# A change to a kernel

A Trainium2 kernel in raw Bass. Each change is traced through the code before it is run; then its result is given, and at the end why.

## The inputs

From the reference program:

~~~python
D_MODEL = 1024
BATCH = 1
SEQ = 512
DEPTH = 2
DEC_BATCH = 8
DEC_SEQ = 1
PAST_LEN = 2048
PAGE_SIZE = 128
D_SSM = D_MODEL // 2
SSM_GROUP = 16
N_GROUPS = D_SSM // SSM_GROUP
SSM_N = 64
N_HEADS = 8
HEAD_DIM = 64
D_ATT = N_HEADS * HEAD_DIM
IDX_HEADS = 8
IDX_DIM = 64
INDEX_TOPK = 256
Q_BLOCK = 32
IDX_SCALE = IDX_DIM ** -0.5 * IDX_HEADS ** -0.5
ATT_SCALE = HEAD_DIM ** -0.5
D_FF = 2816
EPS = 1e-6
IN_WIDTHS = (D_SSM, D_ATT, D_ATT, D_ATT, IDX_HEADS * IDX_DIM, IDX_DIM, IDX_HEADS, D_MODEL, D_MODEL)
IN_WIDTH = sum(IN_WIDTHS)
kernel_name = "hybrid_s5_dsa_macaron_decode_step"
_gather_rows = jax.vmap(lambda rows, ids: rows[ids])
~~~

The reference program's inputs, by name, type and shape:

~~~text
x_prompt: float32 [1, 512, 1024]
x_sample: float32 [8, 1, 1024]
cache_k: float32 [2, 160, 128, 8, 64]
cache_v: float32 [2, 160, 128, 8, 64]
cache_idx_k: float32 [2, 160, 128, 64]
state_ssm_re: float32 [2, 8, 32, 64]
state_ssm_im: float32 [2, 8, 32, 64]
page_table: int32 [8, 16]
c_prompt: float32 [1, 1024]
c_sample: float32 [8, 1024]
mod_w: float32 [2, 1024, 9216]
mod_b: float32 [2, 9216]
norm_pre: float32 [2, 3, 1024]
norm_post: float32 [2, 3, 1024]
ffn1_in: float32 [2, 1024, 5632]
ffn1_out: float32 [2, 2816, 1024]
w_in: float32 [2, 1024, 4680]
ssm_log_dt: float32 [2, 32]
ssm_a_re: float32 [2, 32, 64]
ssm_a_im: float32 [2, 32, 64]
ssm_b_re: float32 [2, 32, 64, 16]
ssm_b_im: float32 [2, 32, 64, 16]
ssm_c_re: float32 [2, 32, 16, 64]
ssm_c_im: float32 [2, 32, 16, 64]
ssm_d: float32 [2, 512]
glu_w: float32 [2, 512, 1024]
glu_v: float32 [2, 512, 1024]
w_branch_attn: float32 [2, 512, 1024]
w_out: float32 [2, 1024, 1024]
ffn2_in: float32 [2, 1024, 5632]
ffn2_out: float32 [2, 2816, 1024]
~~~

## The kernel

This version passes the check below. Parts that the changes do not touch are left out, as marked.

~~~python
import concourse.bass as bass
import concourse.mybir as mybir
import numpy as np
FP32 = mybir.dt.float32
FP32R = mybir.dt.float32r
BF16 = mybir.dt.bfloat16
I32 = mybir.dt.int32
ALU = mybir.AluOpType
ACT = mybir.ActivationFunctionType
AX = mybir.AxisListType
P = 128
EPS = 1e-6
BIG = 1e30
CAUSAL_FILL = -3.0e38
TAKEN = -3.3e38
class Chain:
    def __init__(self, eng, sem):
        self.eng, self.sem, self.n, self.off = eng, sem, 0, None
    def __call__(self, ins):
        ins.then_inc(self.sem, 1)
        self.n += 1
        return ins
    def wait(self, back=0):
        self.eng.wait_ge(self.sem, self.n - back if self.off is None else self.off + (self.n - back))
    def step(self, ins):
        self(ins)
        self.wait()
    def rolled(self, trips, per, body, first=0):
        n0 = self.n
        if trips - first > 1:
            with self.eng.Fori(first, trips - 1) as i:
                self.off = (i - first) * per if first else i * per
                body(i)
                assert self.n == n0 + per, (self.n - n0, per)
            self.off = None
            self.n = n0 + (trips - 1 - first) * per
        n1 = self.n
        body(trips - 1)
        assert self.n == n1 + per, (self.n - n1, per)
class Chunk:
    def __init__(self, base, shift, elems, before, in_place=False):
        self.before = before
        self.slot, self.shift, self.elems, self.base, self.in_place = base % 4, shift, elems, base, in_place
    def number(self, plus=0):
        return self.base + plus if self.shift is None else self.shift + (self.base + plus)
    def arrivals(self):
        n = 16 * (self.base // 4 + 1) + self.before
        return n if self.shift is None else self.shift * 4 + n
def build(nc, io, dims):
    (L, T, DEC, DM, DFF, DSSM, GC, NG, NS, H, HD, IH, IDX, PAST, PAGE, NPHYS, TOPK_P, TOPK_S) = dims
    KD = DM // P
    TOK = T + DEC
    HALF = TOK // 2
    TT = T // P
    NC = 1 + DEC
    FT = DFF // P
    FH = [(FT // 4 + 1) * 2, FT - (FT // 4 + 1) * 2]
    NPG = PAST // PAGE
    GP = NG // 2
    DA = H * HD
    HPAD = TOK
    W_U, W_Q, W_V, W_QI = 0, DSSM, DSSM + 2 * DA, DSSM + 3 * DA
    W_KI = W_QI + IH * IDX
    KIW = IDX + IH
    W_GA = W_KI + KIW
# ... lines 66 to 72 stand in the diff
        def __init__(self, phase, trips, first_tile, group=None, of_layer=0, mods_before=0, opening='stage', rate=1):
            self.phase, self.trips, self.first_tile, self.opening = phase, trips, first_tile, opening
            self.group, self.of_layer, self.mods_before, self.rate = group, of_layer, mods_before, rate
    def gate_phases(l):
# ... lines 77 to 84 stand in the diff
            ffn1 = ([Gates('f1i0', 1, 0), Gates('f1j0', n0 - 1, 2, ahead, l, mods, 'after plain')],
                    [Gates('f1i1', left, 0, ahead + n0 - 1, l, mods + n0 - 1),
                     Gates('f1j1', n1 - left, 2 * left, opening='after mods')])
        if l < L - 1:
            mods = FIRST_BESIDE + l * GROUPS
            ffn2 = ([Gates('f2i0', 1, 0), Gates('f2j0', n0 - 1, 2, 0, l + 1, mods, 'after plain')],
                    [Gates('f2i1', n1, 0, n0 - 1, l + 1, mods + n0 - 1)])
        else:
            ffn2 = ([Gates('f2i0', n0, 0)], [Gates('f2i1', n1, 0)])
        return {1: ffn1, 2: ffn2}
    def mods_added(l):
        return 1 + FIRST_BESIDE + l * GROUPS
    OUT_PAIRS = (1, 0, 2, 3)
    def in_phases(segments):
        return [(s.phase, 4 * s.trips, BLK, 2 * s.trips, 2 * s.trips) for s in segments]
    plans = []
    c = a = d = 0
    for l in range(L):
        phases, evicts_a, evicts_d = {}, {}, {}
        segments = gate_phases(l)
        for name, chunks, elems, ea, ed in (
                [('mod', 0, BLK, MOD_PAIRS, MOD_PAIRS)] * (l == 0) +
                in_phases(segments[1][0]) + [('f1o0', 16, FH[0] // 2 * P, 8, 0)] +
                in_phases(segments[1][1]) + [('f1o1', 16, FH[1] // 2 * P, 0, 8),
                ('qi', 4, BLK, 4, 0), ('ki', 1, KD * KIW, 1, 0), ('u', 4, BLK, 4, 0), ('gates', 16, BLK, 16, 0),
                ('qk', 8, BLK, 8, 0), ('v', 4, BLK, 5, 0),
                ('glu', 16, 4 * P, 0, 0), ('br', 8, 4 * P, 0, 8), ('wo', 8, BLK, 8, 0)] +
                in_phases(segments[2][0]) + [('f2o0', 16, FH[0] // 2 * P, 8, 0)] +
                in_phases(segments[2][1]) + [('f2o1', 16, FH[1] // 2 * P, 0, 8)]):
            phases[name] = (c, chunks, elems)
            evicts_a[name], evicts_d[name] = a, d
            c, a, d = c + chunks, a + ea, d + ed
        plans.append((phases, evicts_a, evicts_d, segments))
    CHUNKS = c
    q_hold = nc.dram_tensor("q_hold", (DEC, DA), FP32, kind="Internal").ap()
    x_hold = nc.dram_tensor("x_hold", (P, KD * TOK), FP32, kind="Internal").ap()
    sizes = [e for plan in plans for (_, n, e) in plan[0].values() for _ in range(n)]
    def in_place(base):
        return any(plan[0]['qi'][0] <= base < plan[0]['f2i0'][0] for plan in plans)
    def sb(name, shape, dt=FP32):
        return nc.alloc_sbuf_tensor(name, shape, dt)
    x_at = (nc.sbuf_base + 31) // 32 * 32
    if x_at > nc.sbuf_base:
        nc.alloc_sbuf_tensor("align", [P, x_at - nc.sbuf_base], mybir.dt.uint8)
    xT = sb("xT", [P, KD, TOK])
    h_at = (nc.sbuf_base + 31) // 32 * 32
    h_hi = nc.alloc_sbuf_tensor("h_hi", [P, KD, HPAD], FP32R)
    l_at = (nc.sbuf_base + 31) // 32 * 32
    h_lo = nc.alloc_sbuf_tensor("h_lo", [P, KD, HPAD], FP32R)
    modT = sb("modT", [P, 72, NC])
    vecT = sb("vecT", [P, 124])
    preA = sb("preA", [P, 3, KD, NC])
    postG = sb("postG", [P, 3, KD, NC])
    c_st = sb("c_st", [P, 4, P], FP32R)
    c32 = sb("c32", [P, KD, 32])
    ident = sb("ident", [P, P])
    ones = sb("ones", [P, P])
    halves_sel = sb("halves_sel", [P, 2 * NC])
    samesample = sb("samesample", [P, P])
    before = sb("before", [P, P])
    steps = sb("steps", [P, P])
    pT_at = (nc.sbuf_base + 31) // 32 * 32
    pT = sb("pT", [P, 2, T])
    spread = sb("spread", [DEC, P])
    owner = sb("owner", [P, DEC])
    lastpage = sb("lastpage", [P, 1])
    parity = sb("parity", [P, 2])
    ident32 = sb("ident32", [P, 2 * GC])
    r_s = sb("r_s", [P, DEC])
    R_s = sb("R_s", [P, DEC])
    small = sb("small", [P, DEC])
    std = sb("std", [P, TT + 1])
    r_tok = sb("r_tok", [P, TT + 1])
    R_tok = sb("R_tok", [P, TT + 1])
    t_tok = sb("t_tok", [P, TT + 1])
    ssq = sb("ssq", [P, TT + 1])
    hs = sb("hs", [P, 3, KD, DEC])
    eps = sb("eps", [P, 1])
    pages = sb("pages", [P, 2], I32)
    pagef = sb("pagef", [P, 2])
# ... lines 165 to 553 left out
    def split_here(phase, i):
        return not (phase in ('f1i0', 'f2i0') and type(i) is int and i == 0)
# ... lines 556 to 566 left out
    def layer(l):
# ... lines 568 to 575 left out
        def chunk(name, j, i=0, stride=0):
            base = phases[name][0] + j
            if type(i) is int:
# ... lines 579 to 581 left out
        def rows_of(name, k0, nk, col, width, lds=lds):
            return W[name][lds, k0 * P if type(k0) is int else 0:(k0 + nk) * P if type(k0) is int else nk * P,
# ... lines 584 to 588 left out
        class parts:
            def sync(sp):
# ... lines 591 to 605 left out
                def mod_load(s, i, m, j):
                    sp.wait_ge(mod_used, i * (4 * s.rate) + (OPENED + 4 * (s.mods_before + m) + j - 3))
                    sp.dma_start(mod_stage[j][:].rearrange("p (k n) -> p k n", k=2),
                                 rows_of('mod_w', 2 * j, 2, i * (512 * s.rate) + (s.group + m) * 512, 512, bass.ds(s.of_layer, 1)))\
                        .then_inc(mod_full[j], 16)
                def ffn_in(s, name, f0):
                    phase = s.phase
                    def pair(i):
                        for j in range(4):
                            load(chunk(phase, j, i, 4),
                                 rows_of(name, 0, KD, (j % 2) * DFF + (f0 + s.first_tile + i * 2 + j // 2) * P, P))
                            if s.group is not None:
                                if type(i) is int and i == j == 0 and phase in ('f1j0', 'f2j0'):
                                    sp.wait_ge(h_lo_ready, (N + (1 if phase == 'f1j0' else 3)) * KD)
                                if s.rate == 1:
# ... lines 621 to 624 left out
                        if type(i) is int and i == 0 and phase == 'f2j0':
# ... lines 626 to 744 left out
            def scalar(act):
# ... lines 746 to 789 left out
                if l == 0:
                    for g in range(MOD_PAIRS):
                        mod_pair(g)
                    split(chunk('f1i0', 0))
                    split(chunk('f1i0', 1))
# ... lines 795 to 809 left out
                def ffn_in(s):
                    phase = s.phase
                    ea, ed = evicts_a[phase], evicts_d[phase]
                    def body(i):
                        for m in range(2):
# ... lines 815 to 824 left out
                            if s.group is not None and (m == 1 or s.rate == 2):
                                n = m if s.rate == 2 else 0
                                act.wait_ge(mod_used, i * (4 * s.rate) + (OPENED + 4 * (s.mods_before + n) + 4))
                                act.wait_ge(rows_turned, i * s.rate + (MOD_PAIRS + s.mods_before + n))
                                nc.scalar.activation(modrow[:], PS[:, 3, 0, 0:256], ACT.Copy).then_inc(rows_copied, 1)
                        if type(i) is int and i == 0 and phase == 'f2j0':
# ... lines 831 to 858 left out
                if l == 0:
                    split(chunk('f1i0', 2))
                    y_std(0)
                else:
                    y_std(N)
                    split(chunk('f1i0', 2))
# ... lines 865 to 1131 left out
            def tensor(pe):
# ... lines 1133 to 1137 left out
                def mod_rows(s, i, m, j):
                    pe.wait_ge(mod_full[j], i * (16 * s.rate) + 16 * (OPENED // OPEN + s.mods_before + m + 1))
# ... lines 1140 to 1241 left out
                def ffn_in(s, j=None):
# ... lines 1243 to 1245 left out
                    if s.opening != 'after plain':
                        pe.wait_ge(ev_d, ed)
                    def turn_beside(i, m=0):
                        pe.wait_ge(mod_added, i * s.rate + (s.mods_before + m))
                        if i is s.trips:
                            kept_running(PS[:, 3, 1, :], 3)
                        pe.wait_ge(rows_copied, i * s.rate + (s.mods_before + m))
# ... lines 1253 to 1255 left out
                    def body(i, h_waits=None):
                        if h_waits is not None:
                            tiles_together((0, 1, 2), [chunk(phase, q, i, 4) for q in range(3)], (h_hi, h_lo), h_waits)
                        for m in range(2):
                            for gu in range(2):
# ... lines 1261 to 1265 left out
                                elif m == gu == 0 and beside:
                                    if not (type(i) is int and i == 0):
                                        pe.wait_ge(ev_d, i * 2 + ed)
                                    pair = 0
                                else:
# ... lines 1271 to 1273 left out
                                    if pair == 3 and type(i) is int and s.opening == 'after mods':
# ... lines 1275 to 1277 left out
                                if m == gu == 0 and type(i) is int:
                                    evicted(phase)
                                if gu == 0 and beside and (m and s.rate == 2 or not m and not (type(i) is int and i == 0)):
                                    turn_beside(i, m)
                                if gu == 1 and beside and (m or s.rate == 2):
                                    for j in range(4):
                                        mod_rows(s, i, m if s.rate == 2 else 0, j)
                    if j is not None:
                        pe.wait_ge(hs_ready, j + 1)
                    def trip(i):
                        body(i, KD * j if j is not None and type(i) is int else None)
                        if type(i) is int and phase == 'f2j0':
# ... lines 1290 to 1294 left out
                def ffn_out(phase, n, adds, mods):
# ... lines 1296 to 1299 left out
                    with pe.Fori(0, 2) as i:
                        for u in range(4):
                            if u:
                                evicted(phase)
                            if u == 2 and mods is not None:
                                pe.wait_ge(mod_added, mods + 1)
# ... lines 1306 to 1308 left out
                def ffn(which, j):
                    for half in range(2):
                        for s in segments[which][half]:
                            ffn_in(s, j if s.phase in ('f1i0', 'f2i0') else None)
# ... lines 1313 to 1320 left out
                else:
                    evicted('f1i0')
# ... lines 1323 to 1709 left out
            def vector(dve):
# ... lines 1711 to 1736 left out
                if l == 0:
                    for g in range(MOD_PAIRS):
                        pair_added(g)
                    split(chunk('f1i0', 0))
                    split(chunk('f1i0', 1))
                    dve.wait_ge(ev_d, MOD_PAIRS)
                    dve.sem_inc(mod_added, 1)
                    scales(0, post=False)
                def clear_sum():
                    own.step(nc.vector.memset(ssum[:], 0.0))
                def add_square(n):
                    dve.wait_ge(sq_ready, n + 1)
                    if n:
                        dve.wait_ge(sq_added, n)
                    nc.vector.tensor_tensor(ssum[:], ssum[:], sq[:, n % 2, :], ALU.add).then_inc(sq_added, 1)
                def clear_gated_sums(acc):
                    own.step(nc.vector.memset(acc[:], 0.0))
                def gated_sums(j, m, acc):
                    n = j * KD + m
                    dst, x, y = tmpn[:, m % 2], xT[:, m], yT[:, m]
                    own(nc.vector.scalar_tensor_tensor(dst[:, 0:T], y[:, 0:T], postG[:, j % 3, m, 0:1], x[:, 0:T], ALU.mult, ALU.mult))
                    own.step(nc.vector.tensor_tensor(small[:], y[:, T:TOK], postG[:, j % 3, m, 1:NC], ALU.mult))
                    own(nc.vector.tensor_tensor(dst[:, T:TOK], small[:], x[:, T:TOK], ALU.mult))
                    own(nc.vector.tensor_tensor(hf[:, m % 2, T:TOK], small[:], small[:], ALU.mult))
                    if m < KD - 1:
                        add_square(n + KD)
                    own.wait()
                    if n:
                        dve.wait_ge(xg_added, n)
                    nc.vector.tensor_tensor(acc[:, 0], acc[:, 0], dst, ALU.add).then_inc(xg_added, 1)
                    if n:
                        dve.wait_ge(gsq_added, n)
                    dve.wait_ge(gsq_ready, n + 1)
                    nc.vector.tensor_tensor(acc[:, 1], acc[:, 1], hf[:, m % 2], ALU.add).then_inc(gsq_added, 1)
                r_wide, R_wide = PS[:, 3, 0, :], PS[:, 3, 1, :]
                def y_roots(n):
                    dve.wait_ge(std_ready, 2 * n)
                    nc.vector.reciprocal(r_tok[:], std[:]).then_inc(root_ready, 1)
                def x_roots(j):
                    dve.wait_ge(root_ready, 2 * j + 2)
                    dve.wait_ge(sums_ready, j + 2)
                    xg, gg = PS[:, 0, 1, 0:TT + 1], PS[:, 1, 0, 0:TT + 1]
                    own.step(nc.vector.tensor_tensor(t_tok[:], r_tok[:], gg, ALU.mult))
                    own.step(nc.vector.scalar_tensor_tensor(t_tok[:], xg, 2.0, t_tok[:], ALU.mult, ALU.add))
                    own.step(nc.vector.tensor_tensor(t_tok[:], t_tok[:], r_tok[:], ALU.mult))
                    nc.vector.scalar_tensor_tensor(ssq[:], t_tok[:], 1.0 / DM, ssq[:], ALU.mult, ALU.add).then_inc(ssq_ready, 1)
                    dve.wait_ge(std_ready, 2 * j + 3)
                    nc.vector.reciprocal(R_tok[:], std[:]).then_inc(root_ready, 1)
                def stepped(j, k):
                    own.step(nc.vector.scalar_tensor_tensor(tmpn[:, k % 2, 0:T], yT[:, k, 0:T], postG[:, j % 3, k, 0:1],
                                                            r_wide, ALU.mult, ALU.mult))
                    nc.vector.tensor_tensor(xT[:, k, 0:T], xT[:, k, 0:T], tmpn[:, k % 2, 0:T], ALU.add).then_inc(x_ready, 1)
                def normed(j, k):
                    n = j * KD + k
                    if j:
                        dve.wait_ge(x_ready, n - KD + 1)
                    if n >= 2:
                        dve.wait_ge(h_hi_ready, n - 1)
                    nc.vector.tensor_tensor(sq[:, n % 2, 0:T], xT[:, k, 0:T], R_wide, ALU.mult).then_inc(xn_ready, 1)
                def first_modulate():
                    dve.wait_ge(std_ready, 1)
                    nc.vector.reciprocal(R_tok[:], std[:]).then_inc(root_ready, 1)
                    own(nc.vector.tensor_copy(ssq[:], PS[:, 0, 0, 0:TT + 1]))
                    dve.wait_ge(r_spread, 1)
                    for k in range(KD):
                        normed(0, k)
                def step_and_modulate(j):
                    x_roots(j - 1)
                    dve.wait_ge(r_spread, 2 * j)
                    for k in range(KD):
                        stepped(j - 1, k)
                        if k == 0:
                            dve.wait_ge(r_spread, 2 * j + 1)
                        normed(j, k)
                def ffn_in(s):
                    phase, first_group = s.phase, s.group
                    ea, ed, hh = evicts_a[phase], evicts_d[phase], hid_done(s)
                    def rows_beside(i, m=0):
                        dve.wait_ge(rows_turned, i * s.rate + (MOD_PAIRS + s.mods_before + m))
                        if phase == 'f2j0':
                            dve.wait_ge(vec_ready, l + 2)
                        bias = vecT[:, bass.ds(i * (4 * s.rate) + (48 + 4 * (first_group + m) - 4), 4)]
                        nc.vector.tensor_tensor(modT[:, bass.ds(i * (4 * s.rate) + (4 * (first_group + m) - 4), 4), :],
                                                PS[:, 3, 1, 0:4 * NC].rearrange("p (q c) -> p q c", c=NC),
                                                bias.unsqueeze(2).to_broadcast([P, 4, NC]), ALU.add).then_inc(mod_added, 1)
                    def body(i):
                        for m in range(2):
                            if m or split_here(phase, i):
                                split(chunk(phase, 2 * m + 2, i, 4))
                            split(chunk(phase, 2 * m + 3, i, 4))
                            if m == 1 and first_group is not None and not (type(i) is int and i == 0):
                                rows_beside(i)
                            dve.wait_ge(ev_a, i * 2 + (ea + m + 1))
                            dve.wait_ge(chunk_used, chunk(phase, 2 * m + 1, i, 4).number(1))
                            up = 0 if m == 1 and first_group is not None else 2 * m + 1
                            nc.vector.tensor_tensor(hidf[:, m, :].rearrange("p (a n) -> p a n", a=2),
                                                    sil[:, m, :].rearrange("p (a n) -> p a n", a=2),
                                                    PS[:, up, :, 0:HALF], ALU.mult).then_inc(ev_d, 1)
                            dve.wait_ge(ev_d, i * 2 + (ed + m + 1))
                            dve.wait_ge(hid_hi_ready, i * 2 + (hh + m + 1))
                            f = bass.ds(i * 2 + (s.first_tile + m), 1)
                            nc.vector.tensor_tensor(hid_lo[:, f, :], hidf[:, m:m + 1, :], hid_hi[:, f, :].bitcast(FP32),
                                                    ALU.subtract).then_inc(hid_lo_ready, 1)
                            if m == 1 and first_group is not None and s.rate == 2:
                                rows_beside(i, 1)
                    each(dve, s.trips, body)
                    if first_group is not None:
                        rows_beside(s.trips)
                def ffn_out(phase):
                    def body(i):
                        for u in range(4):
                            split(chunk(phase, 2 * u + 2, i, 8))
                            split(chunk(phase, 2 * u + 3, i, 8))
                    trips(dve, 2, body)
                def ffn_out_added(phase, norm, gate=None):
                    clear_sum()
                    if gate is not None:
                        clear_gated_sums(acc_ffn)
                    for m in range(KD):
                        split(chunk(phase, 2 * m + 2))
                        split(chunk(phase, 2 * m + 3))
                        ym = yT[:, m, :].rearrange("p (b n) -> p b n", b=2)
                        dve.wait_ge(chunk_used, chunk(phase, 2 * m + 1).number(1))
                        nc.vector.tensor_tensor(ym, ym, PS[:, OUT_PAIRS[m % 4], :, 0:HALF], ALU.add).then_inc(ev_d, 1)
                        if gate is not None:
                            dve.wait_ge(ev_d, evicts_d[phase] + m + 1)
                            gated_sums(gate, m, acc_ffn)
                        elif m < KD - 1:
                            add_square(8 * norm + m)
                def ffn(which, norm, gate=None):
                    for s in segments[which][0]:
                        ffn_in(s)
                    ffn_out(f'f{which}o0')
                    dve.wait_ge(ev_a, evicts_a[f'f{which}o0'] + 8)
                    for s in segments[which][1]:
                        ffn_in(s)
                    if which == 1:
                        dve.wait_ge(mod_added, mods_added(l))
                        if l == 0:
                            scales(0, pre=False)
                        scales(1)
                        scales(2)
                    elif not is_last:
                        dve.wait_ge(mod_added, mods_added(l) + FT // 2 - 1)
                        scales(0)
                    ffn_out_added(f'f{which}o1', norm, gate)
                if l == 0:
                    split(chunk('f1i0', 2))
                    first_modulate()
                else:
                    y_roots(N)
                    split(chunk('f1i0', 2))
                    step_and_modulate(N)
                ffn(1, N + 1, N)
                y_roots(N + 1)
                split(chunk('qi', 2))
                step_and_modulate(N + 1)
                split(chunk('qi', 3))
                own.step(nc.vector.scalar_tensor_tensor(page_no[:], layer_no[:], float(NPHYS), pagef[:, 0:1], ALU.mult, ALU.add))
                nc.vector.tensor_copy(idxp[:], page_no[:]).then_inc(page_rows_ready, 1)
                def V(i):
                    return sm[:, i, :]
                def tt(o, a, b, op):
                    own.step(nc.vector.tensor_tensor(o, a, b, op))
                def ts(o, a, s1, s2, o1, o2=None):
                    own.step(nc.vector.tensor_scalar(o, a, s1, s2, o1, o2) if o2 is not None else
                             nc.vector.tensor_scalar(o, a, s1, None, o1))
                def stt(o, a, s, b, o1, o2):
                    own.step(nc.vector.scalar_tensor_tensor(o, a, s, b, o1, o2))
                eye8 = ident[0:DEC, 0:DEC].unsqueeze(2).to_broadcast([DEC, DEC, IH])
                IDX_SCALE = IDX ** -0.5 * IH ** -0.5
                def samples_operands():
                    own.step(nc.vector.memset(qs[:], 0.0))
                    for r in range(2):
                        for s in range(2):
                            own(nc.vector.tensor_copy(
                                qs[64 * s:64 * s + 64, s].rearrange("p b (f r) -> p r f b", r=2)[:, r],
                                qiT[64 * r:64 * r + 64, :, T:TOK]))
                    dve.wait_ge(w_turned, 1)
                    own(nc.vector.tensor_copy(w_s[:, 0:IDX], PS[0:DEC, 2, 0, 0:IDX]))
                    own.step(nc.vector.tensor_scalar(w_s[:, IDX:KIW], PS[0:DEC, 2, 0, IDX:KIW], IDX_SCALE, None, ALU.mult))
                    own(nc.vector.tensor_tensor(wdg[:], w_s[:, IDX:KIW].unsqueeze(1).to_broadcast([DEC, DEC, IH]), eye8, ALU.mult))
                    own(nc.vector.tensor_copy(knb[:].rearrange("p (b g) -> p b g", g=NPG),
                                              kiT[0:IDX, T:TOK].unsqueeze(2).to_broadcast([IDX, DEC, NPG])))
                    own.wait()
                    dve.sem_inc(smp_ready, 1)
                def new_keys():
                    dve.wait_ge(first_scored, 1)
# ... lines 1925 to 2690 left out
~~~

## The check

Each version is built for the chip and then run in the instruction-level simulator with its race detector on. The run must end, and the outputs must be finite and agree with the reference within bounds. A version can fail by a data race, a semaphore race, a deadlock, NaN or inf, wrong values, a read of memory that it has not written, or a refusal by the build. The simulator fills memory that was never written with NaN and refuses most reads of bytes that still belong to an earlier tile. The race detector takes semaphore waits and drains, with what follows from them, as order. Queue order serves between TensorE's matmuls and transposes, except in the row-tile case below; on another engine it does not order a compute instruction's write after an earlier compute instruction's read, whatever the distance. It also counts as data races, when nothing orders them, two engines on one PSUM bank and 32-partition quadrant, reads included; two matmuls from different row tiles of one tiling mode into one bank and quadrant; and two Pool instructions in which different Q7 cores both read or both write the same 16 partitions, the cores being counted from each operand's start partition. A wait on an engine's compute instruction covers its earlier compute instructions. Most reads of SBUF or PSUM bytes last written under another tensor's name are refused, padding included.

## Change 1, to the kernel above

~~~diff
--- before.py
+++ after.py
@@ -66,7 +66,7 @@
     LC = 4
     BLK = 8 * P
     GROUPS = 9 * DM // 512
-    MOD_FIRST = 8
+    MOD_FIRST = 4
     MOD_PAIRS = MOD_FIRST // 2
     FIRST_BESIDE = GROUPS - MOD_FIRST
     class Gates:
@@ -77,8 +77,11 @@
         n0, n1 = FH[0] // 2, FH[1] // 2
         ahead = n0 - 1 + n1
         if l == 0:
-            ffn1 = ([Gates('f1i0', 1, 0), Gates('f1j0', n0 - 1, 2, MOD_FIRST, 0, 0, 'after plain')],
-                    [Gates('f1i1', n1, 0, MOD_FIRST + n0 - 1, 0, n0 - 1)])
+            early = 2 * (n0 - 1)
+            left = FIRST_BESIDE - early
+            ffn1 = ([Gates('f1i0', 1, 0), Gates('f1j0', n0 - 1, 2, MOD_FIRST, 0, 0, 'after plain', rate=2)],
+                    [Gates('f1i1', left, 0, MOD_FIRST + early, 0, early),
+                     Gates('f1j1', n1 - left, 2 * left, opening='after mods')])
         else:
             left = GROUPS - ahead - (n0 - 1)
             mods = FIRST_BESIDE + (l - 1) * GROUPS + ahead
~~~

### Trace

1. The diff, hunk by hunk.
   - Hunk 1: `MOD_FIRST` 8 to 4. So `MOD_PAIRS` goes 4 to 2 and `FIRST_BESIDE` 10 to 14 (`GROUPS` = 9*1024/512 = 18). It touches the opening rows, the bases of `ev_a`/`ev_d`, `rows_turned` and `mod_added`.
   - Hunk 2: layer 0 `f1j0` gets `rate=2`; `f1i1` shrinks to `left` trips; a new `f1j1` follows. It touches `mod_stage`, `modrow`, `PS[:, 3, 0]`, `PS[:, 3, 1]`, `modT`, `mod_full`, `mod_used`, `rows_copied`, `rows_turned`, `mod_added`.

2. Segment counts. `FT` = 22, so `FH` = [12, 10], n0 = 6, n1 = 5. `early` = 10, `left` = 4. `f1j0` runs 5 trips on tiles 2..11 with groups 4..13; `f1i1` 4 trips on tiles 0..7 with groups 14..17; `f1j1` 1 trip on tiles 8, 9. All 18 groups and all 22 tiles are met once. Chunks in the second half are 16 + 4 = 20, as the former 5*4. Evictions per engine are 8 + 2 = 10, as before.

3. Are the opening groups enough for what is read early? Four groups fill 16 columns of `modT`, two sets of KD = 8. The opening calls `scales(0, post=False)`, and `ffn` does `scales(0, pre=False)` only after `wait_ge(mod_added, mods_added(l))`. With shift and scale first, 16 columns cover the pre part; the body of `scales` is left out. `gated_sums` reads `postG` in `ffn_out_added`, after that wait.

4. `mod_added` totals. Opening 1, `f1j0` 10, `f1i1` 4: 15. `mods_added(0)` = 1 + 14 = 15. Layer 0's `ffn2` starts from mods 14 with 5 + 5 groups; layer 1's `ffn1` starts at 14 + 10 = 24 and adds 5 + 3, total 33 = 1 + 14 + 18. These agree.

5. Column writes at rate 2. `rows_beside(0,1)` starts at 4*(4+1)-4 = 16, group 4. `rows_beside(1,0)`: 8+16-4 = 20, group 5; `(1,1)`: 24, group 6; `(4,1)`: 48, group 12; `rows_beside(5)`: 40+12 = 52, group 13. `f1i1` begins with i = 1: 4+56-4 = 56, group 14, and ends at 16+52 = 68, columns 68..71. The bias ends at 119 < 124. No gap.

6. Can PE overwrite `PS[:, 3, 0]` before ACT has copied it? For rate 2, `turn_beside(0,1)` waits `rows_copied` 1 before `mod_rows` of m = 1; ACT's copy for n = 0 waits `mod_used` OPENED+4. `turn_beside(1,0)` waits 2 and `(1,1)` waits 3. At the end, i = 5 waits 10; ACT's five trips give ten copies. PE writes and ACT reads of the bank are ordered.

7. Is `PS[:, 3, 1]` turned over unread rows? `turn_beside(0,1)` waits `mod_added` 1 (opening); `(1,0)` waits 2, given by `rows_beside(0,1)`; `(1,1)` waits 3, given by `rows_beside(1,0)`; i = 5 waits 10 = 1 + 9. DVE waits `rows_turned` MOD_PAIRS+1, +2, +3 in the same order. In `f1i1`, i = 1 waits 11 = 1 + 10.

8. Is there a cycle in a middle trip, say i = 2? PE at m = 1, gu = 0 waits `mod_added` 5, from `rows_beside(2,0)`. DVE runs that at m = 1 before its product and needs `rows_turned` from m = 0, already issued by PE. DVE's preceding splits of chunks 4 and 5 reuse slots of chunks 0 and 1, spent by PE at m = 0. ACT's n = 0 copy needs PE's m = 0 rows and, through `rows_turned`, PE's `turn_beside(2, 0)`. `rows_beside(i,1)` follows the m = 1 product, and PE's next trip needs only that product in `ev_d`. No circle closes in the printed waits.

9. Staging. `mod_load` waits `i*8 + OPENED + 4*(mods_before+m) + j - 3`, the last use of slot j by the preceding group; `mod_full` counts one 16 per group and slot. For `f1i1` both go on from 10 groups. The rate 2 branch of the SP loop is left out, as are `OPENED` and `OPEN`; they cannot be tested here. The source column `i*1024 + (group+m)*512` is right.

10. `f1j1` has no group, so `up` = 3 at m = 1, and its opening 'after mods' has a wait at pair 3 whose line is left out. Layer 1 uses the same segment kind after its own `f1i1`; here it has one trip, whose i is the int 0, as in `f1i0`.

11. Weighing: all printed counts close, and the rate 2 paths exist on every engine. The riskiest access is the second turn per trip into `PS[:, 3, 1]`, closed by `pe.wait_ge(mod_added, i * s.rate + (s.mods_before + m))`. What remains is the left-out SP branch and opening counts. The forecast is a pass.

Verdict before the run: it passes the check (chance of passing: 80 in 100).

### Result

The version deadlocked.

~~~text
DeadlockException: Deadlock detected!
simulate(): machine quiescent with 9 timeline(s) still parked — deadlock:
  Core 0: ACT waits for SP, SP waits for PE, PE waits for DVE, DVE waits for ACT.
  The program has branches, so an instruction said to be still to come may never run.
  Core 0: ACT is stuck at I-2293 (RegisterAlu, just before kernel.py:759): stage_full1 (Sem101) is 80 and must be >= 96. SP I-477 (DMACopy, kernel.py:602) adds 16 on each pass of its loop, and SP is stuck in that loop at I-29773; 52 more instructions would add to it.
  Core 0: SP is stuck at I-29773 (FusedRegOps, just before kernel.py:611): mod_used (Sem109) is 28 and must be >= 29. PE I-6866 (Matmult, kernel.py:1137) adds 1 on each pass of its loop, and PE is stuck in that loop at I-6937; 47 more instructions would add to it.
  Core 0: PE is stuck at I-6937 (EventSemaphore, just before kernel.py:1137): mod_added (Sem250) is 2 and must be >= 3. DVE I-22445 (TensorTensor, kernel.py:1822) would add 1, but comes 3 instructions after I-22443, where DVE is stuck; 19 more instructions would add to it.
  Core 0: DVE is stuck at I-22443 (TensorTensor, kernel.py:1720): hi_done (Sem116) is 13 and must be >= 14. ACT I-2252 (Activation, kernel.py:759) adds 1 on each pass of its loop, and ACT is stuck in that loop at 
~~~

## Trying a fix

DVE's `split` waits for `hi_done` 14, so for chunk 13; ACT waits for that chunk in `stage_full1` 96. SP, likely just past the load of chunk 12, is held in `mod_load(s, 2, 0, 0)` at `mod_used` 29. Three groups beside the opening (16 + 12 = 28) are used; the 29th comes from the first of PE's `mod_rows(s, 1, 1, j)`. Before it, `turn_beside(1, 1)` waits for `mod_added` 3, which `rows_beside(1)` gives, and DVE calls that after splitting chunks 12 and 13. The ring closes. The change's `rate=2` puts a second turn inside the trip; at rate 1 the addition was needed only in the next trip. One repair is to add the rows before the lookahead splits. Moving DVE's call keeps the staging order and every count.

~~~diff
--- before.py
+++ after.py
@@ -1825,9 +1825,9 @@
                     def body(i):
                         for m in range(2):
+                            if m == 1 and first_group is not None and not (type(i) is int and i == 0):
+                                rows_beside(i)
                             if m or split_here(phase, i):
                                 split(chunk(phase, 2 * m + 2, i, 4))
                             split(chunk(phase, 2 * m + 3, i, 4))
-                            if m == 1 and first_group is not None and not (type(i) is int and i == 0):
-                                rows_beside(i)
                             dve.wait_ge(ev_a, i * 2 + (ea + m + 1))
                             dve.wait_ge(chunk_used, chunk(phase, 2 * m + 1, i, 4).number(1))
~~~

At m = 1 DVE has already waited for the use of chunk 1 of its trip, which follows `turn_beside(i, 0)` on PE. So the moved call adds no dependence on a later chunk, and PE can reach the second group's matmuls that SP needs. No count or buffer changes, and the rate 1 segments keep their order of turns. The left-out staging branch and the single trip of `f1j1` may still hide a second fault. Chance of passing: 80 in 100.

The patched version passed the check.

The pass confirms that the moved call removes the ring; the patched version was not run on a chip. It cures the fault and keeps `rate=2`. It gives up some lookahead: the m = 1 splits now follow the addition, in the rate 1 segments too, where a condition on `s.rate` could keep the old order. The 16 in "16 + 12 = 28" stands for the left-out `OPENED`; it was inferred.

## Why change 1 failed

The rule comes from the code: each queue stops at an unmet wait, so an increment cannot serve a wait that stands, through other queues, ahead of it. Before the change `turn_beside(i)` needed only the addition made in the trip before. The Trainium skill's page on debugging hangs lists an unsatisfiable set of semaphore waits as a cause, so a chip would hang on the same waits (not run).

The trace in hindsight. Step 8 asked the right question and closed it wrongly. "DVE's preceding splits of chunks 4 and 5 reuse slots of chunks 0 and 1, spent by PE at m = 0" shows that the slots were free, and assumed from this that the chunks would arrive. They are loads of the next trip, on the SP queue that also runs `mod_load`. Its sentence "PE's next trip needs only that product in `ev_d`" is false too: `turn_beside(i + 1, 0)` also waits for the addition of `rows_beside(i, 1)`, as step 7 had found for (1, 0), though that wait is not part of this cycle. Step 9 had the needed threshold, the preceding group's use of the slot, but never placed it between SP's chunk loads.

The printed loop has `load(chunk(phase, j, i, 4), ...` and then staging under `if s.group is not None:`. The exact rate 2 staging lines are left out, yet the shared queue was visible.

Step 11's riskiest wait is the very one on which PE stuck. Step 11 took it as closing a data hazard and did not ask what stood before its increment on DVE; the patched version changes just that order.

To carry over. When a change makes one queue need another queue's result earlier than before, as a doubled rate does here, list what stands ahead of that result on its own queue. Follow each wait there through the other queues, together with what stands ahead of its increment, and check that none leads back to a point at or behind the wait for the result, on the queue that needs it.
